# A change to a kernel

A Trainium2 kernel in raw Bass. Each change is traced through the code before it is run; then its result is given, and at the end why.

## The inputs

From the reference program:

~~~python
D_MODEL = 1024
BATCH = 1
SEQ = 256
DEPTH = 2
CHUNK = 64
Q_BLOCK = 128
ROPE_THETA = 500000.0
HEAD_DIM = 64
MLA_HEADS = 8
DIFF_HEADS = 4
FOX_HEADS = 4
D_MIX = (MLA_HEADS + DIFF_HEADS + FOX_HEADS) * HEAD_DIM
MLA_Q_RANK = 384
MLA_KV_RANK = 256
MLA_NOPE = 64
MLA_ROPE = 32
MLA_V = HEAD_DIM
DIFF_QK = HEAD_DIM // 2
DIFF_V = HEAD_DIM
DIFF_ROT = DIFF_QK // 4
DIFF_W = DIFF_HEADS * HEAD_DIM
FOX_W = FOX_HEADS * HEAD_DIM
IN_SPLITS = (MLA_Q_RANK, MLA_KV_RANK, MLA_ROPE,
             DIFF_W, DIFF_W, DIFF_W,
             FOX_W, FOX_W, FOX_W, FOX_HEADS)
IN_COLS = MLA_Q_RANK + MLA_KV_RANK + MLA_ROPE + 3 * DIFF_W + 3 * FOX_W + FOX_HEADS
N_EXPERTS = 16
N_GROUPS = 4
GROUP_SIZE = N_EXPERTS // N_GROUPS
TOP_K = 2
D_EXPERT = 512
DEEPNORM_ALPHA = (2 * DEPTH) ** 0.25
DEEPNORM_BETA = (8 * DEPTH) ** -0.25
LN_EPS = 1e-5
RMS_EPS = 1e-6
NEG_INF = -1e30
F32 = jnp.float32
D_FF = 2816
FFN_RESIDUAL = 0.5
SSD_HEADS = 16
SSD_HEAD_DIM = 64
SSD_GROUPS = 2
WINDOW = 128
def setup_inputs(seed=0):
    out = dict(first_inputs(seed))
    for name, value in second_inputs(seed + 1).items():
        if name != "x":
            out[name + "_2"] = value
    return out
def setup_inputs(seed=0):
    import zlib
    import numpy as np
    out = dict(_drawn_inputs(seed))
    spreads = {}
    factors = {'mla_q_norm_g': 8.0,
     'mla_kv_norm_g': 3.213,
     'diff_lam_k1': 3.323,
     'diff_subln_g': 2.715,
     'mem_norm_2': 7.332,
     'mem_knorm_2': 8.0,
     'ssd_conv_b_2': 3.858,
     'attn_bqkv_2': 4.569,
     'attn_qnorm_2': 7.84,
     'attn_knorm_2': 8.0,
     'attn_sinks_2': 18.825,
     'attn_bo_2': 4.142,
     'xattn_norm_2': 8.0,
     'xattn_qnorm_2': 8.0}
    for name, (base, spread) in spreads.items():
        noise = np.random.default_rng([zlib.crc32(name.encode()), seed]).standard_normal(out[name].shape)
        drawn = base * np.exp(spread * noise) if base else spread * noise
        out[name] = jnp.asarray(drawn.astype(out[name].dtype))
    for name, factor in factors.items():
        out[name] = (out[name] * factor).astype(out[name].dtype)
    return out
~~~

## The kernel

This version passes the check below. Parts that the changes do not touch are left out, as marked.

~~~python
from collections import Counter, namedtuple
from dataclasses import dataclass
from contextlib import ExitStack
import math
import numpy as np
import concourse.bass as bass
from concourse import mybir
F32 = mybir.dt.float32
F32R = mybir.dt.float32r
I32 = mybir.dt.int32
ACT = mybir.ActivationFunctionType
ALU = mybir.AluOpType
AXX = mybir.AxisListType.X
D, T, DEPTH, HD = 1024, 256, 2, 64
F, NE, FE = 2816, 16, 512
CW = 2048
# ... lines 17 to 21 left out
IN_PARTS = {"cq": 384, "ckv": 256, "kr": 32, "dq": 256, "dk": 256, "dv": 256, "fq": 256, "fk": 256, "fv": 256, "ff": 4}
IN_ORDER = ("dq", "dk", "dv", "fq", "fk", "fv", "ff", "kr", "cq", "ckv")
IN_COLS = sum(IN_PARTS.values())
# ... lines 25 to 66 left out
        at, i = 64 * (h % 2) + 32 * (h // 2 % 2), h // 4
# ... lines 68 to 78 left out
    at, out = 0, {}
# ... lines 80 to 101 left out
    at = 0
# ... lines 103 to 109 left out
def plan_moving(K, N, wide=512):
    out = []
    for n0 in range(0, N, wide):
        w = min(wide, N - n0)
        per = CW // w
# ... lines 115 to 118 left out
def pack_moving(W, wide=512):
    K, N = W.shape
# ... lines 121 to 163 left out
def pack_weights(i):
    out = {}
    for l in range(DEPTH):
        at, cols = 0, {}
# ... lines 168 to 173 stand in the diff
        out[f"uq{l}"] = pack_moving(i["mla_w_uq"][l])
        out[f"ukv{l}"] = pack_moving(i["mla_w_ukv"][l])
# ... lines 176 to 250 left out
    def tick(self, *keys, sem=None, by=1):
        sem = sem or self.name
        self.n[sem] += by
        for key in keys:
            self.K.at[key] = Mark(sem, self.n[sem])
        return self.K.sem[sem], by
# ... lines 257 to 259 left out
    def need(self, *keys):
        out = []
        for key in keys:
            if key is None or self.dry:
                continue
            if isinstance(key, list):
                out += self.need(*key)
                continue
            sem, value = key if isinstance(key, Mark) else self.K.at[key]
            if value > self.seen.get(sem, 0):
                self.seen[sem] = value
                out.append((self.K.sem[sem], value))
        return out
# ... lines 273 to 285 left out
        after = Counter(c.n)
# ... lines 287 to 329 left out
def mixed(main, side, places):
    at = 0
    for place in places:
        while at < place:
            next(main)
            at += 1
        next(side)
    run(side)
    run(main)
# ... lines 339 to 351 left out
def bc(ap, axis, n):
    ap = ap.unsqueeze(axis)
    shape = list(ap.shape)
    shape[axis] = n
    return ap.broadcast_to(shape)
# ... lines 357 to 360 left out
PAIRS = [(0, 1), (2, 3)]
# ... lines 362 to 369 left out
class Kernel:
# ... lines 371 to 386 left out
        self.maskr = sb("maskr", 640, F32R)
        self.identr = self.maskr[:, 0:128]
# ... lines 389 to 393 left out
        self.bank = [ctx.enter_context(nc.psum_tensor(f"bank{i}", [128, 512], F32)) for i in range(8)]
# ... lines 395 to 397 left out
        self.at = {}
        self.ident = self.c("ident")
        self.zto = self.c("zto")
        self.tri, self.ones = self.zto[:, 128:256], self.zto[:, 256:384]
        self.lam = self.small[:, 0:8]
# ... lines 403 to 427 left out
    def room(self, at, n, count=None):
        if count is None:
            return self.scr[:, at:at + n]
        return [self.scr[:, at + i * n:at + (i + 1) * n] for i in range(count)]
# ... lines 432 to 434 left out
        name, at, n = self.chunks[i]
# ... lines 436 to 472 left out
    def moving_pe(self, t, c, S, name, Kd, N, ready, free, src=None, turned=False, pairs=PAIRS, wide=512, quarters=None):
# ... lines 474 to 522 left out
    def pair_pe(self, t, c, S, name, f, bank, ready, free, turned=False):
# ... lines 524 to 560 left out
    def turn_pe(self, t, c, S, tag, src, kts, ready, free, b0=4, strip=None):
# ... lines 562 to 572 left out
    def turn_act(self, a, c, S, tag, kts, scale=None, free=None, hi=None, b0=4):
        hi = self.thi if hi is None else hi
        for n, k0 in enumerate(range(0, kts, 2)):
# ... lines 576 to 582 left out
            else:
                for j in range(kk):
                    a.activation(hi[:, (k0 + j) * T:(k0 + j + 1) * T], bank[:, j * T:(j + 1) * T], ACT.Copy,
                                 scale=self.vec(scale, k0 + j)).then_inc(*c.tick((S, tag, "hi", n)))
    def turn_dve(self, v, c, S, tag, kts, scale=None, free=None, hi=None, lo=None, b0=4):
# ... lines 588 to 605 left out
    def turned(S, tag, kts=8):
# ... lines 607 to 622 left out
        for tt in range(2):
# ... lines 624 to 628 left out
        for tt in range(2):
# ... lines 630 to 642 left out
        for tt in range(2):
# ... lines 644 to 667 left out
        for tt in range(2):
            self.rms_act(a, c, S, ("n", tt), src[tt], 1, D, ready[tt], 64 + 8 * tt, junk)
    def rms_x_dve(self, v, c, S, src, out):
        for tt in range(2):
# ... lines 672 to 677 left out
        for tt in range(2):
# ... lines 679 to 686 left out
    def heads_pe(self, t, c, S, tag, src, n, width, ready, banks, free):
        for m, part in enumerate(self.blocks(n)):
            bank = self.bank[banks[m % len(banks)]]
            for w in c.need(ready, (S, tag, "ev", m - len(banks)) if m >= len(banks) else free[m]):
                t.wait_ge(*w)
            for j, (i, tt) in enumerate(part):
                ins = t.transpose(bank[0:width, j * 128:(j + 1) * 128], src(tt, i), self.ident)
            ins.then_inc(*c.tick((S, tag, "tp", m)))
    def heads_act(self, a, c, S, tag, n, width, dst, banks, p0=0, free=None):
        for m, part in enumerate(self.blocks(n)):
            if m % 2 == 0:
                for w in c.need((S, tag, "tp", m), free):
                    a.wait_ge(*w)
                i0 = part[0][0] * T
                a.activation(dst[p0:p0 + width, i0:i0 + len(part) * 128],
                             self.bank[banks[m % len(banks)]][0:width, :len(part) * 128], ACT.Copy).then_inc(
                    *c.tick((S, tag, "ev", m)))
    def heads_dve(self, v, c, S, tag, n, width, dst, banks, p0=0, free=None):
        for m, part in enumerate(self.blocks(n)):
            if m % 2:
                for w in c.need((S, tag, "tp", m), free):
                    v.wait_ge(*w)
                i0 = part[0][0] * T
                v.tensor_copy(dst[p0:p0 + width, i0:i0 + len(part) * 128],
                              self.bank[banks[m % len(banks)]][0:width, :len(part) * 128]).then_inc(
# ... lines 712 to 717 stand in the diff
            for p in range(4):
                order.append((u, p))
                yield
            order.append((u, 4))
        order = []
        interleave([one(u) for u in range(n)], 2)
        return order
    def attention_pe(self, t, c, S, units, ready, free, sc, pt, lean=False, order=None):
# ... lines 726 to 737 stand in the diff
                        hb = min(per, H - j)
                        t.matmul(bank[:, :hb * nk], self.identr, bc(unit["mask"], 1, hb), start=True, stop=False)
                    m = unit["scores"](t, bank[:, (j % per) * nk:(j % per + 1) * nk], unit["heads"][j],
                                       j % per == per - 1 or j == H - 1)
                m.then_inc(*c.tick((S, "scores", u)))
            elif p == 3:
                for n in range(H * nt // 4):
                    prior = [(S, "pt", w, n) for w in range(u) if units[w]["nb"] > n][-1:]
                    for w in c.need((S, "exp", u), prior or free[2]):
                        t.wait_ge(*w)
                    for q in range(4):
                        at = (4 * n + q) * 128
                        m = t.transpose(self.bank[4 + n][:, q * 128:(q + 1) * 128], sc[u % 2][:, at:at + 128], self.ident)
                    m.then_inc(*c.tick((S, "pT", u, n)))
            elif p == 4:
                hp = 512 // dv
                for i in range((H + hp - 1) // hp):
                    hb = min(hp, H - i * hp)
                    if lean:
                        bank, prior = self.bank[PAIRS[u % 2][i]], None
                    else:
                        bank = self.bank[6 + (u + i) % 2]
                        prior = [(S, "o", u - 1), (S, "o", u - 2) if u > 1 else None] if u else free[3]
                    for w in c.need([(S, "pt", u, n) for n in range(H * nt // 4)], prior):
                        t.wait_ge(*w)
                    for j in range(i * hp, i * hp + hb):
                        for k in range(nt):
                            m = t.matmul(bank[:, (j - i * hp) * dv:(j - i * hp + 1) * dv],
                                         pt[u % 2][:, (j * nt + k) * 128:(j * nt + k + 1) * 128],
                                         unit["v"](j, k), start=(k == 0), stop=(k == nt - 1))
                    m.then_inc(*c.tick((S, "pv", u, i)))
            yield
    def attention_dve(self, v, c, S, units, pt, st2=None, lean=False, order=None):
# ... lines 771 to 777 stand in the diff
                for i in range((H + per - 1) // per):
                    hb = min(per, H - i * per)
                    for w in c.need((S, "scores", u), (S, "o", u - 2) if u > 1 else None):
# ... lines 781 to 785 left out
                if "shift" in unit:
                    v.scalar_tensor_tensor(m, m, scale, unit["shift"], ALU.mult, ALU.add).then_inc(*c.tick())
                    for w in c.need(c.last):
                        v.wait_ge(*w)
                    v.tensor_tensor(b, unit["shift"], m, ALU.subtract).then_inc(*c.tick((S, "bias", u)))
                elif "sink" in unit:
                    v.scalar_tensor_tensor(r3(m, H // 2), r3(m, H // 2), scale, unit["sink"], ALU.mult, ALU.max).then_inc(
# ... lines 793 to 795 left out
                    v.tensor_tensor(r3(x, H // 2), unit["sink"], r3(m, H // 2), ALU.subtract).then_inc(*c.tick())
                    v.tensor_scalar(b, m, -1.0, None, ALU.mult).then_inc(*c.tick((S, "bias", u)))
                else:
                    v.tensor_scalar(b, m, -scale, None, ALU.mult).then_inc(*c.tick((S, "bias", u)))
            elif p == 3:
# ... lines 801 to 807 left out
                if "lam" in unit:
                    for w in c.need(c.last):
                        v.wait_ge(*w)
                    v.tensor_scalar(s[:, 1:H:2], s[:, 1:H:2], unit["lam"], None, ALU.mult).then_inc(*c.tick())
# ... lines 812 to 816 left out
            elif p == 4:
                hp = 512 // dv
                for i in range((H + hp - 1) // hp):
# ... lines 820 to 824 left out
                    if "lam" in unit:
# ... lines 826 to 829 left out
                        v.tensor_tensor(r3(unit["out"], dv), o8[:, 0:hb:2, :], o8[:, 1:hb:2, :], ALU.subtract).then_inc(
# ... lines 831 to 834 left out
                    else:
                        v.tensor_tensor(r3(unit["out"], dv)[:, i * hp:i * hp + hb, :], ps, rr, ALU.mult).then_inc(
                            *c.tick((S, "o", u)))
            yield
    def attention_act(self, a, c, S, units, sc, pt, order=None):
# ... lines 840 to 846 stand in the diff
                for j in range(H):
                    for w in c.need((S, "bias", u), [(S, "pT", u - 2, n) for n in range(units[u - 2]["nb"])] if u > 1 else None):
# ... lines 849 to 854 left out
            elif p == 3:
                for w in c.need((S, "pT", u, 0), (S, "o", u - 2) if u > 1 else None):
                    a.wait_ge(*w)
                a.activation(pt[u % 2][:, 0:512], self.bank[4][:, :], ACT.Copy).then_inc(*c.tick((S, "pt", u, 0)))
            yield
    def gated_pe(self, t, c, S, name, plan, ready, turned, free4, free0, aside=None, quad=False):
# ... lines 861 to 897 left out
    def gated_act(self, a, c, S, name, plan, at, gate=False, aside=None, quad=False, factor=None):
# ... lines 899 to 916 left out
    def gated_pool(self, g, c, S, plan, at, gate, aside=None):
# ... lines 918 to 925 left out
    def gated_dve(self, v, c, S, name, plan, at, gate=False, aside=None, quad=False, factor=None):
# ... lines 927 to 939 left out
                        v.tensor_copy(factor.row, self.bank[0][:, :T]).then_inc(*c.tick((S, "row")))
# ... lines 941 to 955 left out
    def add_dve(self, v, c, S, name, pair_turn, bias=None, split=True):
# ... lines 957 to 961 left out
        for tt in range(2):
# ... lines 963 to 975 left out
    def xs(S):
        return [(S, "x", 0), (S, "x", 1)]
    def half_squares_act(self, a, c, S, before, junk):
        for tt in range(2):
# ... lines 980 to 997 left out
        for tt in range(2):
# ... lines 999 to 1007 left out
        for tt in range(2):
# ... lines 1009 to 1029 left out
        for tt in range(2):
# ... lines 1031 to 1036 left out
        xs = self.mixer_rooms()["y"]
        for tt in range(2):
# ... lines 1039 to 1051 left out
    def mixer_rooms(self):
        q_at = 2 * IN_COLS
        at = q_at + 4096
        proj = self.room(0, IN_COLS, 2)
# ... lines 1056 to 1062 stand in the diff
        R["o_mla"] = self.room(q_at, 512, 2)
        R["o_diff"] = [self.gb_[:, 1152 + 256 * tt:1408 + 256 * tt] for tt in range(2)]
        R["o_fox"] = [self.col(proj, tt, "fq") for tt in range(2)]
        return R
    @staticmethod
    def col(proj, tt, n):
        return proj[tt][:, IN_AT[n]:IN_AT[n] + IN_PARTS[n]]
    def mixer_units(self, l, S):
        R = self.mixer_rooms()
# ... lines 1072 to 1106 stand in the diff
    PLAN = [(0, 0), None, (0, 1), (1, 0), None, (0, 2), (1, 1), None, (0, 3), (1, 2), None, (0, 4), (1, 3), None, (1, 4), None,
            (2, 0), None, (2, 1), (3, 0), None, (2, 2), (3, 1), None,
            (2, 3), None, (3, 2), (2, 4), None, (3, 3), (4, 0), None, (4, 1), None, None, (3, 4), (4, 2), (4, 3), None,
# ... lines 1110 to 1113 left out
        for tt in range(2):
            self.rms_act(a, c, S, ("dn", tt), o[tt], 4, 64, (S, "o", 2), 80 + 8 * tt, self.gb_[:, 1088:1152])
    def diff_means_dve(self, v, c, S):
        for tt in range(2):
            self.rms_dve(v, c, S, ("dn", tt), 4, 64, 1e-6, 80 + 8 * tt)
    def diff_pow(self, g, c, S):
        for tt in range(2):
            self.rms_pool(g, c, S, ("dn", tt), 4, 80 + 8 * tt)
    def diff_scaled_dve(self, v, c, l, S, o):
        lam_init = 0.8 - 0.6 * math.exp(-0.3 * l)
        for tt in range(2):
# ... lines 1125 to 1127 left out
            v.tensor_tensor(x, x, bc(self.st[:, col + 4:col + 8], 2, 64), ALU.mult).then_inc(*c.tick())
# ... lines 1129 to 1132 left out
    def mixer_pe(self, t, c, l):
        S, (before, ln, src) = f"mix{l}", self.before_mixer(l)
        R = self.mixer_rooms()
        proj, q, kf = R["proj"], R["q"], R["kf"]
        col = lambda tt, i: self.col(proj, tt, i)
        wi_a, wi_b, wi_c, uq, ukv, wo_b, wo_a = (f"{n}{l}" for n in ("wi_a", "wi_b", "wi_c", "uq", "ukv", "wo_b", "wo_a"))
        ev = lambda name, turn: [(S, name, "ev", turn, tt) for tt in range(2)]
        for w in c.need("const" if l == 0 else joined(before)):
            t.wait_ge(*w)
        self.ln_turn_pe(t, c, S, "x", before, src, [None] * 4)
# ... lines 1143 to 1162 stand in the diff
            t.matmul(self.bank[6][:, 0:4], self.tri, lf[0], start=True, stop=True)
            t.matmul(self.bank[6][:, 4:8], self.ones, lf[0], start=True, stop=False)
            t.matmul(self.bank[6][:, 4:8], self.tri, lf[1], start=False, stop=True).then_inc(*c.tick((S, "cums")))
# ... lines 1166 to 1182 left out
            self.turn_pe(t, c, S, "ob", None, 4, [(S, "dn", 0), (S, "dn", 1), (S, "o", 4)], self.heads(S, "hk", 8)[2:], b0=6,
                         strip=lambda tt, k: R["o_diff" if k < 2 else "o_fox"][tt][:, k % 2 * 128:k % 2 * 128 + 128])
# ... lines 1185 to 1191 stand in the diff
        wo = self.moving_pe(t, c, S, wo_a, 512, D, self.turned(S, "oa", 4), [[(S, "o", 6)] * 2, [(S, "o", 7)] * 2], turned=True,
                            quarters=512)
# ... lines 1194 to 1197 left out
        for tt in range(2):
# ... lines 1199 to 1205 left out
        for tt in range(2):
# ... lines 1207 to 1209 left out
    def mixer_act(self, a, c, l):
        S, (before, ln, src) = f"mix{l}", self.before_mixer(l)
        R = self.mixer_rooms()
        proj, q, kf, qT, kT = (R[n] for n in ("proj", "q", "kf", "qT", "kT"))
        wi_a, wi_b, wi_c, uq, ukv, wo_b, wo_a = (f"{n}{l}" for n in ("wi_a", "wi_b", "wi_c", "uq", "ukv", "wo_b", "wo_a"))
# ... lines 1215 to 1217 left out
        for n in range(4):
# ... lines 1219 to 1225 left out
            a.activation(self.thi[:, n * 512:(n + 1) * 512], xT[n // 2][:, n % 2 * 512:n % 2 * 512 + 512], ACT.Copy).then_inc(
                *c.tick((S, "x", "hi", n)))
        if l == 0:
            for w in c.need("masks"):
                a.wait_ge(*w)
            a.activation(self.maskr[:, :], self.room(2 * D, 640), ACT.Copy).then_inc(*c.tick())
        def proj_in(name, n_cols, c0):
            for turn, n0, w, full in self.pieces(c, name, D, n_cols):
                self.split_act(a, c)
                if full:
                    for x in c.need((S, name, "mm", turn, 0)):
                        a.wait_ge(*x)
                    a.activation(proj[0][:, c0 + n0:c0 + n0 + w], self.bank[(6 if c0 else PAIRS[turn][0])][:, :w],
                                 ACT.Copy).then_inc(*c.tick((S, name, "ev", turn, 0)))
# ... lines 1240 to 1244 left out
        for i, _ in enumerate(proj_in(wi_a, 1024, 0)):
            if i == 0:
                for w in c.need((S, "lam0")):
                    a.wait_ge(*w)
                a.activation(self.lam[:, 0:2], self.lam[:, 0:2], ACT.Exp).then_inc(*c.tick((S, "lam1")))
                if l == 0:
# ... lines 1251 to 1253 left out
                    a.activation(self.sin, att[:, 128:168], ACT.Sin).then_inc(*c.tick("sin"))
                    for w in c.need((S, "angle2")):
# ... lines 1256 to 1271 stand in the diff
            a.activation(both, both, ACT.Abs).then_inc(*c.tick())
            for w in c.need(c.last):
                a.wait_ge(*w)
            a.activation(both, both, ACT.Exp, scale=-1.0).then_inc(*c.tick())
# ... lines 1276 to 1284 left out
            for turn, n0, w, full in self.pieces(c, uq, 384, 768):
                self.split_act(a, c)
                for tt in range(2):
                    for x in c.need((S, uq, "mm", turn, tt)):
                        a.wait_ge(*x)
                    a.activation(q[tt][:, n0:n0 + w], self.bank[6 + tt][:, :w], ACT.Copy).then_inc(*c.tick((S, uq, "ev", turn, tt)))
# ... lines 1291 to 1293 left out
            for turn, n0, w, full in self.pieces(c, ukv, 256, 1024):
                self.split_act(a, c)
                for tt in range(2):
                    h0 = n0 // 128
                    for x in c.need((S, ukv, "mm", turn, tt), (S, "kroped")):
                        a.wait_ge(*x)
                    a.activation(r3(kf[tt], 96)[:, h0:h0 + 4, 0:64], r3(self.bank[6 + tt][:, :w], 128)[:, :, 0:64],
                                 ACT.Copy).then_inc(*c.tick((S, ukv, "k", turn, tt)))
# ... lines 1302 to 1349 left out
        for tt in range(2):
# ... lines 1351 to 1380 left out
    def mixer_dve(self, v, c, l):
        S, (before, ln, src) = f"mix{l}", self.before_mixer(l)
        R = self.mixer_rooms()
        proj, q, kf, vv, qT, kT, y = (R[n] for n in ("proj", "q", "kf", "v", "qT", "kT", "y"))
        col = lambda tt, i: self.col(proj, tt, i)
        row = lambda n: self.row("mla", n)
        wi_a, wi_b, wi_c, uq, ukv, wo_b, wo_a = (f"{n}{l}" for n in ("wi_a", "wi_b", "wi_c", "uq", "ukv", "wo_b", "wo_a"))
# ... lines 1388 to 1422 left out
        for i, _ in enumerate(proj_in(wi_a, 1024, 0)):
            if i == 0:
                lam, prod = self.lam, R["att"][3][:, 0:64]
# ... lines 1426 to 1431 left out
                v.tensor_reduce(lam[:, 0:2], r3(prod, 32), AXX, ALU.add).then_inc(*c.tick((S, "lam0")))
                for w in c.need((S, "lam1")):
                    v.wait_ge(*w)
                v.tensor_tensor(lam[:, 2:3], lam[:, 0:1], lam[:, 1:2], ALU.subtract).then_inc(*c.tick())
                for w in c.need(c.last):
                    v.wait_ge(*w)
                v.tensor_scalar(lam[:, 2:3], lam[:, 2:3], lam_init, None, ALU.add).then_inc(*c.tick())
                if l == 0:
                    self.rotations_dve(v, c, S, R["att"][2])
            if i == 1:
                for tt in range(2):
                    _, _, cd, sd = rot[tt]
# ... lines 1444 to 1453 stand in the diff
            for i, _ in enumerate(proj_in(wi_b, 1024, 1024)):
                if i == 0:
                    self.ln_x(v, c, before, src, 1, "ln_in" if l == 0 else (before, "ln"))
                if i == 3:
# ... lines 1458 to 1461 left out
                    for w in c.need(c.last):
                        v.wait_ge(*w)
# ... lines 1464 to 1471 stand in the diff
                for w in c.need((S, "lln")):
                    v.wait_ge(*w)
# ... lines 1474 to 1476 left out
                for tt in range(2):
                    v.tensor_scalar(r3(R["lb"][tt], 128), bc(lf[tt], 2, 128), -8.0, None, ALU.mult).then_inc(*c.tick((S, "lb")))
# ... lines 1479 to 1482 left out
            v.tensor_copy(self.st[:, 8:16], self.bank[6][:, 0:8]).then_inc(*c.tick((S, "cum")))
            self.turn_dve(v, c, S, "q", 3, hi=self.ahi, lo=self.alo, b0=6)
            scaled(1, "ckv", "kvg", 72)
            for tt in range(2):
# ... lines 1487 to 1490 left out
                v.tensor_copy(r3(kf[tt], 96)[:, :, 64:96], bc(col(tt, "kr"), 1, 8)).then_inc(*c.tick((S, "kroped")))
# ... lines 1492 to 1497 left out
            for turn, n0, w, full in self.pieces(c, ukv, 256, 1024):
# ... lines 1499 to 1504 left out
                for tt in range(2):
                    h0 = n0 // 128
# ... lines 1507 to 1557 left out
        S = f"mix{l}"
        R = self.mixer_rooms()
        for i, at in ((0, 64), (1, 72)):
# ... lines 1561 to 1570 left out
        v.tensor_scalar(st[:, 16:17], st[:, 12:13], st[:, 15:16], -1.0, ALU.mult, ALU.mult).then_inc(*c.tick((S, "shift", tt)))
# ... lines 1572 to 1575 left out
        a.activation(src[tt], src[tt], ACT.Identity, bias=st[:, 16:17], scale=st[:, 15:16]).then_inc(
            *c.tick((S, "scaled", tt)))
    def router_gains_dve(self, v, c, l):
        S, R = f"moe{l}", self.moe_rooms(l)
# ... lines 1580 to 1586 left out
        S, R = f"moe{l}", self.moe_rooms(l)
# ... lines 1588 to 1593 left out
        S, R = f"moe{l}", self.moe_rooms(l)
# ... lines 1595 to 1600 left out
        S, M = f"moe{l}", f"mix{l}"
# ... lines 1602 to 1613 left out
        S, R = f"moe{l}", self.moe_rooms(l)
        for w in c.need((S, "yT", "tp", n)):
            e.wait_ge(*w)
        dst, src = R["xT"][:, n * 512:(n + 1) * 512], self.bank[4 + n][:, :]
# ... lines 1618 to 1622 left out
        S, R, M = f"moe{l}", self.moe_rooms(l), f"mix{l}"
# ... lines 1624 to 1632 left out
        R = {"es": self.room(0, 2048), "xT": self.room(2048, 8 * T), "mm": self.room(4096, D, 2)}
# ... lines 1634 to 1655 left out
        S, R = f"moe{l}", self.moe_rooms(l)
# ... lines 1657 to 1672 left out
        S, R = f"moe{l}", self.moe_rooms(l)
# ... lines 1674 to 1677 left out
        for tt in range(2):
# ... lines 1679 to 1702 left out
        S, R = f"moe{l}", self.moe_rooms(l)
# ... lines 1704 to 1728 left out
        S, R = f"moe{l}", self.moe_rooms(l)
# ... lines 1730 to 1745 left out
        for tt in range(2):
# ... lines 1747 to 1756 left out
        b4, pairs = r3(bi, 4), R["pairs"]
# ... lines 1758 to 1769 left out
        for tt in range(2):
# ... lines 1771 to 1780 left out
        place, cnt, bk = self.st[:, 0:2], g3[:, 8:9], self.bank[2]
# ... lines 1782 to 1793 left out
        v.tensor_reduce(place, r3(g4[:, 0:8], 4), AXX, ALU.add).then_inc(*c.tick((S, "place")))
# ... lines 1795 to 1809 left out
        for tt in range(2):
# ... lines 1811 to 1830 left out
        S, R = f"moe{l}", self.moe_rooms(l)
# ... lines 1832 to 1842 left out
        S, R = f"moe{l}", self.moe_rooms(l)
# ... lines 1844 to 1873 left out
        S, R = f"moe{l}", self.moe_rooms(l)
# ... lines 1875 to 1877 left out
        for tt in range(2):
# ... lines 1879 to 1892 left out
        S, R = f"moe{l}", self.moe_rooms(l)
# ... lines 1894 to 1897 left out
        S, R = f"moe{l}", self.moe_rooms(l)
# ... lines 1899 to 1911 left out
        for tt in range(2):
# ... lines 1913 to 1922 left out
        S, R = f"moe{l}", self.moe_rooms(l)
# ... lines 1924 to 1929 left out
        S, R = f"moe{l}", self.moe_rooms(l)
# ... lines 1931 to 1947 left out
        for tt in range(2):
# ... lines 1949 to 2018 left out
        S, R = f"moe{l}", self.moe_rooms(l)
# ... lines 2020 to 2056 left out
        S, R = f"moe{l}", self.moe_rooms(l)
# ... lines 2058 to 2125 left out
        for tt in range(2):
# ... lines 2127 to 2131 left out
    FFN = {"ffn10": ("ffn1_norm0", "moe1"), "ffn20": ("ffn2_norm0", "cross0"),
# ... lines 2133 to 2144 left out
        gain, before = self.FFN[S]
        free = self.freed(before)
# ... lines 2147 to 2173 left out
        gain, before = self.FFN[S]
# ... lines 2175 to 2192 left out
        gain, before = self.FFN[S]
# ... lines 2194 to 2215 left out
        for tt in range(2):
# ... lines 2217 to 2246 left out
        S, before, wq, wo = f"cross{l}", ("ssd", "swa")[l], f"xwq{l}", f"xwo{l}"
        q, qT, P, pt = self.cross_rooms()
        free = self.freed(before)
        self.raw_turn_pe(t, c, S, before, free[4:])
        n_lo = self.turned(S, "n")
        def heads(n):
            self.heads_pe(t, c, S, ("h", n), lambda tt, i: q[tt][:, (4 * n + i) * 128:(4 * n + i + 1) * 128], 4, 128,
                          [(S, wq, "ev", n, tt) for tt in range(2)], (4 + 2 * n, 5 + 2 * n), n_lo[2 * n:2 * n + 2])
# ... lines 2255 to 2258 left out
        for tt in range(2):
# ... lines 2260 to 2268 left out
        for tt in range(2):
# ... lines 2270 to 2276 left out
        for tt in range(2):
# ... lines 2278 to 2290 left out
    def cross_act(self, a, c, l):
        S, before, wq, wo = f"cross{l}", ("ssd", "swa")[l], f"xwq{l}", f"xwo{l}"
        q, qT, P, pt = self.cross_rooms()
# ... lines 2294 to 2299 left out
        def heads(n):
            for w in c.need((S, ("h", n), "tp", 0)):
                a.wait_ge(*w)
            for i in range(2):
                a.activation(qT[:, (4 * n + i) * T:(4 * n + i + 1) * T], self.bank[4 + 2 * n][:, i * T:(i + 1) * T], ACT.Copy,
                             scale=self.vec(f"xqn{l}", i)).then_inc(*c.tick((S, ("h", n), "ev", 0)))
        for i, (turn, n0, w, full) in enumerate(self.pieces(c, wq, D, D)):
            self.split_act(a, c)
            if full:
                for tt in range(2):
                    for x in c.need((S, wq, "mm", turn, tt), (S, ("n", tt), "r")):
                        a.wait_ge(*x)
                    a.activation(q[tt][:, n0:n0 + w], self.bank[PAIRS[turn % 2][tt]][:, :w], ACT.Copy,
                                 scale=self.rstd(tt)).then_inc(
# ... lines 2314 to 2320 left out
        for tt in range(2):
# ... lines 2322 to 2329 left out
        for tt in range(2):
# ... lines 2331 to 2336 left out
    def cross_dve(self, v, c, l):
        S, before, wq, wo = f"cross{l}", ("ssd", "swa")[l], f"xwq{l}", f"xwo{l}"
        q, qT, P, pt = self.cross_rooms()
# ... lines 2340 to 2343 left out
        def heads(n):
            for w in c.need((S, ("h", n), "tp", 1)):
                v.wait_ge(*w)
            for i in range(2):
                v.tensor_scalar(qT[:, (4 * n + 2 + i) * T:(4 * n + 3 + i) * T], self.bank[5 + 2 * n][:, i * T:(i + 1) * T],
                                self.vec(f"xqn{l}", i), None, ALU.mult).then_inc(*c.tick((S, ("h", n), "ev", 1)))
# ... lines 2350 to 2357 left out
        for tt in range(2):
# ... lines 2359 to 2367 left out
        for tt in range(2):
# ... lines 2369 to 2377 left out
        for tt in range(2):
# ... lines 2379 to 2386 left out
        S = f"cross{l}"
# ... lines 2388 to 2393 left out
        R = {"qkv": self.room(0, 1536, 2), "raw": self.room(3072, 1536), "junk": self.room(3072, 64),
             "att": self.room(6144, D, 4)}
        fixed = self.round_room(4608, 1536)
        R["fixed"], R["window"], R["aliq"], R["alik"] = fixed, fixed[:, 0:256], fixed[:, 256:512], fixed[:, 512:1536]
        at = 6144 + 4096
# ... lines 2399 to 2405 left out
    def swa_units(self):
        R = self.swa_rooms()
        qkv, o = R["qkv"], R["o"]
# ... lines 2409 to 2415 stand in the diff
                    for j in range(per):
                        for b in range(2):
                            h = heads[b * per + j]
                            p0 = 64 * (h % 2)
                            if x is R["aliq"]:
                                x0, y0 = h // 2 % 2 * 128, h // 4 * T + 256 - nk
                            else:
                                x0, y0 = h // 2 * T + tt * 128, h // 4 * T
                            m = t.matmul(banks[b][:, j * nk:(j + 1) * nk], x[p0:p0 + 64, x0:x0 + 128],
                                         y[p0:p0 + 64, y0:y0 + nk], start=False, stop=(x is R["ql"] and j == per - 1))
                return m
            return f
        units = []
        for half in range(2):
            for tt, h0, n in ((0, 8 * half, 8), (1, 8 * half, 4), (1, 8 * half + 4, 4)):
                units.append(dict(
                    ready=[self.turned("swa", f"q{half}", 4), self.turned("swa", "k", 4), ("swa", "fixed")],
                    tt=tt, heads=[*range(h0, h0 + n, 2), *range(h0 + 1, h0 + n, 2)], nk=128 * (tt + 1), nb=n * (tt + 1) // 4, dv=64, scale=0.125,
                    banked=scores(tt), sink=even_odd(self.row("swa", "sink")[:, h0:h0 + n], 1)[:, :, :, 0],
# ... lines 2435 to 2445 left out
        at, H, col = self.SWA[n]
        return self.swa_rooms()["qkv"][tt][:, at:at + 64 * H], H, col + 32 * tt
    def swa_pe(self, t, c):
        S, before = "swa", "ffn11"
        R = self.swa_rooms()
        qkv, att, o, kd = R["qkv"], R["att"], R["o"], R["kd"]
        free = self.freed(before)
        ev = lambda name, turn: [(S, name, "ev", turn, tt) for tt in range(2)]
        qn = lambda n: [(S, "qn", n, tt) for tt in range(2)]
        two = [(6, 7)]
# ... lines 2456 to 2481 left out
    def swa_act(self, a, c):
        S, before = "swa", "ffn11"
# ... lines 2484 to 2526 left out
    def swa_dve(self, v, c):
        S, before = "swa", "ffn11"
# ... lines 2529 to 2643 left out
    def ssd_pe(self, t, c):
# ... lines 2645 to 2653 left out
        U = [(S, "U", f) for f in (2, 3, 4, 5)]
# ... lines 2655 to 3228 left out
~~~

## The check

Each version is built for the chip and then run in the instruction-level simulator with its race detector on. The run must end, and the outputs must be finite and agree with the reference within bounds. A version can fail by a data race, a semaphore race, a deadlock, NaN or inf, wrong values, a read of memory that it has not written, or a refusal by the build. The simulator fills memory that was never written with NaN and refuses most reads of bytes that still belong to an earlier tile.

## Change 1, to the kernel above

~~~diff
--- before.py
+++ after.py
@@ -168,6 +168,10 @@
         for n, w in IN_PARTS.items():
             cols[n] = i["w_in"][l][:, at:at + w]
             at += w
+        for n in ("dq", "dk"):
+            cols[n] = cols[n].reshape(D, 4, 2, 32).transpose(0, 2, 1, 3).reshape(D, 256)
+        for n in ("fq", "fk"):
+            cols[n] = cols[n].reshape(D, 2, 2, 64).transpose(0, 2, 1, 3).reshape(D, 256)
         w_in = np.concatenate([cols[n] for n in IN_ORDER], axis=1)
         out[f"wi_a{l}"], out[f"wi_b{l}"] = pack_moving(w_in[:, :1024]), pack_moving(w_in[:, 1024:2048])
         out[f"wi_c{l}"] = pack_moving(w_in[:, 2048:])
@@ -712,6 +716,22 @@
                     *c.tick((S, tag, "ev", m)))
     def heads(self, S, tag, n):
         return [(S, tag, "ev", m) for m in range(len(self.blocks(n)))]
+    def strips_pe(self, t, c, S, tag, src, bank, ready, free):
+        for w in c.need(ready, free):
+            t.wait_ge(*w)
+        for s in range(2):
+            for tt in range(2):
+                m = t.transpose(self.bank[bank][:, s * T + tt * 128:s * T + tt * 128 + 128],
+                                src(tt)[:, s * 128:(s + 1) * 128], self.ident)
+        m.then_inc(*c.tick((S, tag, "tp")))
+    def strips_act(self, a, c, S, tag, dst, bank, free=None):
+        for w in c.need((S, tag, "tp"), free):
+            a.wait_ge(*w)
+        a.activation(dst[:, 0:2 * T], self.bank[bank][:, :], ACT.Copy).then_inc(*c.tick((S, tag, "ev")))
+    def strips_dve(self, v, c, S, tag, dst, bank, free=None):
+        for w in c.need((S, tag, "tp"), free):
+            v.wait_ge(*w)
+        v.tensor_copy(dst[:, 0:2 * T], self.bank[bank][:, :]).then_inc(*c.tick((S, tag, "ev")))
     @staticmethod
     def parts(n):
         def one(u):
@@ -726,12 +746,12 @@
         for u, p in order or self.parts(len(units)):
             unit = units[u]
             H, nk = len(unit["heads"]), unit["nk"]
-            per, nt, dv = 512 // nk, nk // 128, unit["dv"]
+            per, nt, dv = unit.get("per", 512 // nk), nk // 128, unit["dv"]
             if p == 0:
                 for w in c.need(unit.get("ready", ready), (S, "o" if lean else "exp", u - 2) if u > 1 else free[u]):
                     t.wait_ge(*w)
                 if "banked" in unit:
-                    m = unit["banked"](t, [self.bank[b] for b in PAIRS[u % 2]], unit["heads"])
+                    m = unit["banked"](t, c, [self.bank[b] for b in PAIRS[u % 2]], unit["heads"])
                 for j in range(H if "scores" in unit else 0):
                     bank = self.bank[PAIRS[u % 2][j // per]]
                     if "mask" in unit and j % per == 0:
@@ -771,7 +791,7 @@
         for u, p in order or self.parts(len(units)):
             unit = units[u]
             H, nk = len(unit["heads"]), unit["nk"]
-            per, nt, dv, scale = 512 // nk, nk // 128, unit["dv"], unit["scale"]
+            per, nt, dv, scale = unit.get("per", 512 // nk), nk // 128, unit["dv"], unit["scale"]
             c0 = 96 + 80 * (u % 2)
             m, s, x, b = (self.st[:, c0 + 16 * i:c0 + 16 * i + H] for i in range(4))
             if p == 1:
@@ -840,7 +860,7 @@
         for u, p in order or self.parts(len(units)):
             unit = units[u]
             H, nk, scale = len(unit["heads"]), unit["nk"], unit["scale"]
-            per, nt = 512 // nk, nk // 128
+            per, nt = unit.get("per", 512 // nk), nk // 128
             c0 = 96 + 80 * (u % 2)
             s, x, b = (self.st[:, c0 + 16 * i:c0 + 16 * i + H] for i in (1, 2, 3))
             if p == 2:
@@ -1056,7 +1076,7 @@
         R = {"proj": proj, "q": self.room(q_at, 768, 2), "kf": self.room(q_at + 1536, 768, 2),
              "v": self.room(q_at + 3072, 512, 2), "att": self.room(at, 1024, 4),
              "qT": self.room(at + 4096, 8 * T), "kT": self.room(at + 6144, 8 * T),
-             "fqT": self.room(at + 8192, 4 * T), "fkT": self.room(at + 9216, 4 * T), "y": self.room(at + 8192, D, 2)}
+             "fqT": self.room(at + 8192, 2 * T), "fkT": self.room(at + 9216, 2 * T), "y": self.room(at + 8192, D, 2)}
         R["rt"] = [R["att"][1][:, 0:512], R["att"][1][:, 512:1024]]
         R["rt_late"] = [self.gb_[:, 1664:1920], self.room(at + 10240, 256)]
         R["lb"] = [proj[tt][:, 0:512] for tt in range(2)]
@@ -1072,35 +1092,54 @@
         qT, kT, fqT, fkT, lb = (R[n] for n in ("qT", "kT", "fqT", "fkT", "lb"))
         col = lambda tt, i: self.col(R["proj"], tt, i)
         cum = [self.st[:, 8:12], self.st[:, 12:16]]
-        def unit(tt, heads, out, m, kT_, qT_, p0, p1, **kw):
+        def unit(tt, heads, out, m, kT_, qT_, place, **kw):
             nk = 128 * (tt + 1)
             two = 2 if "lam" in kw else 1
             h0, ng = heads[0] // two, len(heads) // two
+            def score(t, out, h, last):
+                p0, p1, at = place(h)
+                return t.matmul(out, qT_[p0:p1, at + tt * 128:at + tt * 128 + 128], kT_[p0:p1, at:at + nk],
+                                start=False, stop=last)
+            def paired(t, c, banks, heads):
+                per = 512 // nk
+                for j0 in range(0, per, 2):
+                    for b in range(2):
+                        t.matmul(banks[b][:, j0 * nk:(j0 + 2) * nk], self.identr, bc(self.maskr[:, m + 256 - nk:m + 256], 1, 2),
+                                 start=True, stop=False)
+                    for w in c.need(c.last) if j0 else ():
+                        t.wait_ge(*w)
+                    for j in (j0, j0 + 1):
+                        for b in range(2):
+                            x = score(t, banks[b][:, j * nk:(j + 1) * nk], heads[b * per + j], j == j0 + 1)
+                    if j0 + 2 < per:
+                        x.then_inc(*c.tick())
+                return x
             def scores(t, out, h, last):
                 fox = kw.get("fox")
-                m = t.matmul(out, qT_[p0:p1, h * T + tt * 128:h * T + tt * 128 + 128], kT_[p0:p1, h * T:h * T + nk],
-                             start=False, stop=last and not fox)
+                m = score(t, out, h, last and not fox)
                 if fox:
                     m = t.matmul(out, lb[0][:, h * 128:(h + 1) * 128], self.zto[:, 128:128 + nk], start=False,
                                  stop=last and tt == 0)
                     if tt:
                         m = t.matmul(out, lb[1][:, h * 128:(h + 1) * 128], self.zto[:, 0:256], start=False, stop=last)
                 return m
-            return dict(tt=tt, heads=heads, nk=nk, nb=len(heads) * (tt + 1) // 4, dv=64, scores=scores,
-                        mask=self.maskr[:, m + 256 - nk:m + 256], out=out[tt][:, h0 * 64:(h0 + ng) * 64], **kw)
+            return dict(tt=tt, heads=heads, nk=nk, nb=len(heads) * (tt + 1) // 4, dv=64,
+                        **({"banked": paired} if "lam" in kw else {"scores": scores}), mask=self.maskr[:, m + 256 - nk:m + 256], out=out[tt][:, h0 * 64:(h0 + ng) * 64], **kw)
         def vals(src, h0, two=1):
             return lambda j, k: src(k)[:, (h0 + j // two) * 64:(h0 + j // two + 1) * 64]
         units = []
         for tt, hs in ((0, range(8)), (1, range(4)), (1, range(4, 8))):
-            units.append(unit(tt, list(hs), R["o_diff"], 128, kT, qT, 96, 128, scale=32 ** -0.5, lam=self.lam[:, 2:3],
-                              ready=[self.heads(S, "dq", 8), self.heads(S, "dk", 8)],
+            units.append(unit(tt, list(hs), R["o_diff"], 128, kT, qT,
+                              lambda h: (32 * (h // 2), 32 * (h // 2) + 32, h % 2 * T), scale=32 ** -0.5, lam=self.lam[:, 2:3],
+                              ready=[(S, "dq", "ev"), (S, "dk", "ev")],
                               v=vals(lambda k: col(k, "dv"), hs[0] // 2, 2)))
         for tt in (0, 1):
-            units.append(unit(tt, list(range(4)), R["o_fox"], 384, fkT, fqT, 0, 64, scale=0.125, shift=cum[tt], fox=True,
-                              ready=[self.heads(S, "fq", 4), self.heads(S, "fk", 4), (S, "cum"), (S, "lb")],
+            units.append(unit(tt, list(range(4)), R["o_fox"], 384, fkT, fqT,
+                              lambda h: (64 * (h // 2), 64 * (h // 2) + 64, h % 2 * T), per=2, scale=0.125, shift=cum[tt], fox=True,
+                              ready=[(S, "fq", "ev"), (S, "fk", "ev"), (S, "cum"), (S, "lb")],
                               v=vals(lambda k: col(k, "fv"), 0)))
         for tt, hs in ((0, range(8)), (1, range(4)), (1, range(4, 8))):
-            units.append(unit(tt, list(hs), R["o_mla"], 128, kT, qT, 0, 96, scale=96 ** -0.5,
+            units.append(unit(tt, list(hs), R["o_mla"], 128, kT, qT, lambda h: (0, 96, h * T), scale=96 ** -0.5,
                               ready=[self.heads(S, "hq", 8), self.heads(S, "hk", 8)],
                               v=vals(lambda k: R["v"][k], hs[0])))
         return units
@@ -1143,20 +1182,15 @@
         x = self.turned(S, "x")
         for i, _ in enumerate(self.moving_pe(t, c, S, wi_a, D, 1024, x, [(None, None)] * 2, turned=True)):
             if i == 2:
-                self.heads_pe(t, c, S, "dq", lambda tt, h: col(tt, "dq")[:, h * 32:(h + 1) * 32], 8, 32, (S, "roped"),
-                              (4, 5, 6, 7), x)
-            if i == 3:
-                self.heads_pe(t, c, S, "dk", lambda tt, h: col(tt, "dk")[:, h * 32:(h + 1) * 32], 8, 32, (S, "roped"),
-                              (4, 5, 6, 7), self.heads(S, "dq", 8))
-        dk, two = self.heads(S, "dk", 8), [(6, 7)]
+                self.strips_pe(t, c, S, "dq", lambda tt: col(tt, "dq"), 4, (S, "roped"), x)
+                self.strips_pe(t, c, S, "dk", lambda tt: col(tt, "dk"), 5, (S, "roped"), None)
+        two = [(6, 7)]
         def side():
-            yield from self.moving_pe(t, c, S, wi_b, D, 1024, x, [dk[2:4]], pairs=two)
-            self.heads_pe(t, c, S, "fq", lambda tt, h: col(tt, "fq")[:, h * 64:(h + 1) * 64], 4, 64, ev(wi_a, 1),
-                          (6, 7), ev(wi_b, 1))
-            self.heads_pe(t, c, S, "fk", lambda tt, h: col(tt, "fk")[:, h * 64:(h + 1) * 64], 4, 64, ev(wi_b, 0),
-                          (6, 7), self.heads(S, "fq", 4))
-            yield
-            yield from self.moving_pe(t, c, S, wi_c, D, IN_COLS - 2048, x, [self.heads(S, "fk", 4)], pairs=two)
+            yield from self.moving_pe(t, c, S, wi_b, D, 1024, x, [[x[3], x[3]]], pairs=two)
+            self.strips_pe(t, c, S, "fq", lambda tt: col(tt, "fq"), 6, ev(wi_a, 1), ev(wi_b, 1)[0:1])
+            self.strips_pe(t, c, S, "fk", lambda tt: col(tt, "fk"), 7, ev(wi_b, 0), ev(wi_b, 1)[1:2])
+            yield
+            yield from self.moving_pe(t, c, S, wi_c, D, IN_COLS - 2048, x, [[(S, "fq", "ev"), (S, "fk", "ev")]], pairs=two)
             for w in c.need((S, "lf"), ev(wi_c, 0)):
                 t.wait_ge(*w)
             lf = [self.st[:, 0:4], self.st[:, 4:8]]
@@ -1185,7 +1219,8 @@
             yield
             ob = self.turned(S, "ob", 4)
             yield from self.moving_pe(t, c, S, wo_b, 512, D, ob, [ob], (self.thi[:, 4 * T:], self.tlo[:, 4 * T:]), pairs=two, quarters=0)
-        mixed(self.attention_pe(t, c, S, self.mixer_units(l, S), None, [ev(wi_a, 0), ev(wi_a, 1), dk[0:2]],
+        mixed(self.attention_pe(t, c, S, self.mixer_units(l, S), None, [ev(wi_a, 0), ev(wi_a, 1),
+                                                                                [(S, "dq", "ev"), (S, "dk", "ev")]],
                                 R["att"][0:2], R["att"][2:4], lean=True, order=self.ORDER), side(), self.BESIDE)
         c.end((S, "att"))
         self.turn_pe(t, c, S, "oa", lambda tt: R["o_mla"][tt], 4, (S, "o", 7), ev(wo_b, 1), b0=6)
@@ -1256,16 +1291,13 @@
                         a.wait_ge(*w)
                     a.activation(self.cos, att[:, 0:40], ACT.Sin).then_inc(*c.tick("cos"))
             if i == 2:
-                self.heads_act(a, c, S, "dq", 8, 32, qT, (4, 5, 6, 7), p0=96)
-            if i == 3:
-                self.heads_act(a, c, S, "dk", 8, 32, kT, (4, 5, 6, 7), p0=96)
+                self.strips_act(a, c, S, "dq", qT, 4)
         def side():
             for i, _ in enumerate(proj_in(wi_b, 1024, 1024)):
                 if i == 3:
                     squares(0, "cq", 384, [lambda tt: (S, wi_b, "ev", 1, tt)], 64)
                 yield
-            self.heads_act(a, c, S, "fq", 4, 64, R["fqT"], (6, 7), free=self.xs(before))
-            self.heads_act(a, c, S, "fk", 4, 64, R["fkT"], (6, 7))
+            self.strips_act(a, c, S, "fq", R["fqT"], 6, free=self.xs(before))
             both = self.st[:, 0:8]
             for w in c.need((S, "lmin")):
                 a.wait_ge(*w)
@@ -1444,10 +1476,8 @@
                     self.rope(v, c, R["rt"], r3(col(tt, "dq"), 32)[:, :, 0:8], 8, 4, cd, sd, ["cos", "sin", (S, wi_a, "ev", 0, 0)])
                     self.rope(v, c, R["rt"], r3(col(tt, "dk"), 32)[:, :, 0:8], 8, 4, cd, sd, None, (S, "roped"))
             if i == 2:
-                self.heads_dve(v, c, S, "dq", 8, 32, qT, (4, 5, 6, 7), p0=96)
+                self.strips_dve(v, c, S, "dk", kT, 5)
                 self.ln_x(v, c, before, src, 0, "ln_in" if l == 0 else (before, "ln"))
-            if i == 3:
-                self.heads_dve(v, c, S, "dk", 8, 32, kT, (4, 5, 6, 7), p0=96)
         def side():
             lf = [self.st[:, 0:4], self.st[:, 4:8]]
             both, tmp = self.st[:, 0:8], self.st[:, 16:24]
@@ -1464,8 +1494,7 @@
                     v.tensor_scalar(tmp, both, 0.0, None, ALU.min).then_inc(*c.tick((S, "lmin")))
                     means(0, 384, 64)
                 yield
-            self.heads_dve(v, c, S, "fq", 4, 64, R["fqT"], (6, 7))
-            self.heads_dve(v, c, S, "fk", 4, 64, R["fkT"], (6, 7))
+            self.strips_dve(v, c, S, "fk", R["fkT"], 7)
             scaled(0, "cq", "qg", 64)
             yield
             for _ in proj_in(wi_c, IN_COLS - 2048, 2048):
@@ -2409,7 +2438,7 @@
         def scores(tt):
             nk = 128 * (tt + 1)
             per = 512 // nk
-            def f(t, banks, heads):
+            def f(t, c, banks, heads):
                 for b in range(2):
                     t.matmul(banks[b][:, :], self.identr, bc(R["window"][:, 256 - nk:256], 1, per), start=True, stop=False)
                 for x, y in ((R["aliq"], R["alik"]), (R["qh"], self.ahi), (R["qh"], self.alo), (R["ql"], self.ahi)):
~~~

### Trace

1. Inventory in diff order.
   - `pack_weights` permutes the dq, dk (32-wide heads) and fq, fk (64-wide heads) columns of `w_in`.
   - `strips_pe/act/dve` are new: four 128x128 transposes into one bank, then one [128,512] evacuation.
   - `attention_pe/dve/act` take `per` from the unit, and `banked` gains `c`.
   - `fqT`, `fkT` shrink to 2T columns.
   - `mixer_units`: `place`, `score`, `paired`; diff operands now sit at partitions 0..127, columns 0..511 of qT/kT; fox gets `per=2`.
   - `mixer_pe/act/dve`: dq in bank 4 (ACT), dk in bank 5 (DVE), fq in bank 6 (ACT), fk in bank 7 (DVE); new frees for wi_b, wi_c and attention.
   - swa's `f` gains `c`.

2. Does the permutation match `place`? `reshape(D, 4, 2, 32).transpose(0, 2, 1, 3)` sends head h=2a+b to position 4b+a. Strip s=b then holds it at partition 32a. `place` gives 32*(h//2) and column h%2*T. Head 0: (0, 0). Head 3: partition 32, column 256. Head 7: partition 96, column 256. For fox, head 2 goes to position 1, which is strip 0 at partition 64; `place(2)` gives 64..128, column 0. `strips_pe` writes at `s * T + tt * 128`, so tokens are contiguous. Rope uses `r3(col(tt, "dq"), 32)[:, :, 0:8]` with one cos/sin over all heads, so head order is irrelevant there. dv and fv stay unpermuted and are read by the original h. These agree.

3. `paired`, unit 0: nk=128, per=4, heads 0..7. At j0=0 masks start columns 0:256 of both banks. Then come head 0 (rows 0) in bank 0, head 4 (rows 64) in bank 1, head 1 (rows 0) in bank 0, head 5 (rows 64) in bank 1. The last matmul ticks. At j0=2 `c.need(c.last)` waits, masks start 256:512, then heads 2, 3 (rows 32) use bank 0 and 6, 7 (rows 96) use bank 1.
   Could different row tiles meet in one bank? The Trainium skill's tensor-engine page says matmuls complete in program order, so the wait on the j=1, b=1 matmul covers everything before it. Inside each half, a bank sees one partial row tile.
   Does the second `start=True` spoil the first half? On the PSUM page it clears bits of the whole bank, not data; heads 0 and 1 have finished accumulating by then. The data survive.
   The final `x` gets only the `scores` tick, because `if j0 + 2 < per` bars a second increment.

4. Units 1 and 2: nk=256, per=2, so one j0 trip. Unit 2 places heads 4, 5 (rows 64) in one bank and 6, 7 (rows 96) in the other. Operands start at 0, 32, 64 or 96 with 32 rows, which are legal tile positions. `m` inside `paired` is the mask offset and is never assigned there, so the closure is sound.

5. Fox tt=0: per=2, H=4. Heads 0, 1 fill 256 columns of the first bank (rows 0..63), heads 2, 3 the second (rows 64..127). The mask covers hb=2 heads. Full-height `lb` matmuls lie between partial ones, but all share row groups with them. DVE and ACT use the same `per`; their reading lines are left out. The second bank of pair 1 was last used by unit 1; `(S, "o", u - 2)` at u=3 covers its readers. `nb` stays 1.

6. Banks 4 and 5. The dq strip waits `(S, "roped")` and all of `x`; dk follows on the same engine with `x` already seen. The first pT writes to banks 4 and 5 take `free[2]` = dq ev and dk ev. wi_b's free is `[[x[3], x[3]]]`: is x[2], for bank 6, missing? The PE waited on the whole list `x` at the dq strip, so nothing is open.

7. Banks 6 and 7. fq waits ev(wi_a,1), since its columns are 768..1023, and the tt=0 ev of wi_b turn 1, which is bank 6. fk waits ev(wi_b,0), with columns 1024..1279, and the tt=1 ev, bank 7. wi_c then waits fq ev for bank 6 and fk ev for bank 7. Each bank's last reader is named.

8. Removed waits on DVE: `lb` overwrites proj columns 0..511, the dq and dk sources. `strips_dve` for dk waits `(S, "dk", "tp")`, ticked after the dq transposes on the PE. That closes it. fkT at 17736..18247 lies inside y[1]; DVE runs `ln_x(..., 1)` in wi_b's i==0 body before the fk strip, and `ln_x` itself waits on `c.last` after its multiply has read y[1]. ACT's fq write keeps `free=self.xs(before)`.

9. The most serious question: qT and kT now hold diff data in partitions 0..95, where hq and hk later write `qT[0:96, ...]`. Formerly diff stayed at 96..127. Can ACT's hq block 0 (columns 0..511) overwrite it before unit 2's scores read it? `heads_act` waits `(S, "hq", "tp", 0)`. In PLAN, six `None` side steps precede (2, 0): four wi_b pieces (1024 columns, two pieces per 512), the fq/fk step, then wi_c (164 columns, one piece). hq reads `q`, evacuated from uq (two pieces, after wi_c), so its transposes are issued after (2, 0). With in-order completion, the tp increment implies unit 0..2 scores are done. hk follows ukv, later still. The write-after-write is ordered too: dq ev and dk ev, then scores, then tp, then the new write. The hq call lines themselves are left out.

10. Deadlock check. DVE at i==2 waits for dk tp; the PE issues it at its own i==2, needing `roped` from DVE's i==1. ACT waits for dq tp likewise. DVE's fk wait depends on wi_b evacuations already issued earlier on ACT and DVE. No cycle appears.

11. Interface. swa's `f` has the new `c`; `attention_pe` passes it. The variable `dk` vanished from `mixer_pe`; no printed line still uses it. Diff units carry `mask` without `scores`; the loop runs `H if "scores" in unit else 0`, so zero trips. Rows read in qT and kT are written in full by the strips.

12. Forecast: a pass. The riskiest new access is hq/hk reusing partitions 0..95 of qT/kT, closed by the wait on `(S, tag, "tp", m)` with PE order after (2, 0). The remaining doubt is the omitted lines and the row-tile ordering in shared banks.

Verdict before the run: it passes the check (chance of passing: 82 in 100).

### Result

The version passed the check. It also gave the right result on a Trainium2 chip.

## Why change 1 passed

A near version failed with a data race:

~~~text
PsumBankConflict: PSUM bank conflict (core 0): PE WRITE(bank0) and the earlier PE WRITE(bank0) both use PSUM bank 0, partitions 0-31, and nothing orders them: the earlier instruction is PE instruction #125 and engine PE is only synchronized with PE instructions through #96. PSUM collision: two Tensor Engine matmuls from different row tiles (stationary operands at SBUF partitions 0 and 32, tiling mode 32x128) write the same PSUM bank quadrant (partitions 0-127 and 0-127) without ordering. The PE array runs different row tiles of one tiling mode concurrently; on trn2 this is NRT error 1004 (PSUM_COLLISION) at 4 or more fp32 columns per matmul and silently wrong sums at 1-2 columns.
[cut]
~~~

From that version to this one (the hunks that bear on the fault; 4 others are left out):

~~~diff
--- before.py
+++ after.py
@@ -745,10 +747,10 @@
             unit = units[u]
             H, nk = len(unit["heads"]), unit["nk"]
-            per, nt, dv = 512 // nk, nk // 128, unit["dv"]
+            per, nt, dv = unit.get("per", 512 // nk), nk // 128, unit["dv"]
             if p == 0:
                 for w in c.need(unit.get("ready", ready), (S, "o" if lean else "exp", u - 2) if u > 1 else free[u]):
                     t.wait_ge(*w)
                 if "banked" in unit:
-                    m = unit["banked"](t, [self.bank[b] for b in PAIRS[u % 2]], unit["heads"])
+                    m = unit["banked"](t, c, [self.bank[b] for b in PAIRS[u % 2]], unit["heads"])
                 for j in range(H if "scores" in unit else 0):
                     bank = self.bank[PAIRS[u % 2][j // per]]
@@ -1099,5 +1101,5 @@
                 return t.matmul(out, qT_[p0:p1, at + tt * 128:at + tt * 128 + 128], kT_[p0:p1, at:at + nk],
                                 start=False, stop=last)
-            def paired(t, banks, heads):
+            def paired(t, c, banks, heads):
                 per = 512 // nk
                 for j0 in range(0, per, 2):
@@ -1105,7 +1107,11 @@
                         t.matmul(banks[b][:, j0 * nk:(j0 + 2) * nk], self.identr, bc(self.maskr[:, m + 256 - nk:m + 256], 1, 2),
                                  start=True, stop=False)
+                    for w in c.need(c.last) if j0 else ():
+                        t.wait_ge(*w)
                     for j in (j0, j0 + 1):
                         for b in range(2):
                             x = score(t, banks[b][:, j * nk:(j + 1) * nk], heads[b * per + j], j == j0 + 1)
+                    if j0 + 2 < per:
+                        x.then_inc(*c.tick())
                 return x
             def scores(t, out, h, last):
@@ -1130,5 +1136,5 @@
         for tt in (0, 1):
             units.append(unit(tt, list(range(4)), R["o_fox"], 384, fkT, fqT,
-                              lambda h: (64 * (h % 2), 64 * (h % 2) + 64, h // 2 * T), scale=0.125, shift=cum[tt], fox=True,
+                              lambda h: (64 * (h // 2), 64 * (h // 2) + 64, h % 2 * T), per=2, scale=0.125, shift=cum[tt], fox=True,
                               ready=[(S, "fq", "ev"), (S, "fk", "ev"), (S, "cum"), (S, "lb")],
                               v=vals(lambda k: col(k, "fv"), 0)))
~~~

The riskiest place is unit 0's `paired`: `nk` is 128, so each bank holds four heads. In bank 0, heads 0 and 1 sit on rows 0-31, heads 2 and 3 on rows 32-63. In bank 1, heads 4 and 5 use rows 64-95, heads 6 and 7 rows 96-127.

The rule comes from the message and the Trainium skill's PSUM page: two row tiles of one tiling mode must not write one bank quadrant unordered. Program order does not suffice, because the array runs different row tiles concurrently.

The near version lacked `for w in c.need(c.last) if j0 else ():` and `x.then_inc(*c.tick())`. Its message names bank 0, stationary partitions 0 and 32, mode 32x128, with PE synchronized only through #96. That fits unit 0, likely head 0 or 1 against head 2 or 3. The intervening mask matmuls gave no order the checker accepts. Now the first half's last score increments, and the PE waits before the second half's scores; matmuls complete in order, so bank 0's earlier scores are covered too.

Fox had a likely sibling, not reported: `64 * (h % 2)` put rows 0 and 64 in one bank. `per=2` with `h // 2` now gives each bank one row tile. The near version on a chip: not run.

The trace in hindsight. The forecast was right. Step 3 decided it, with steps 4 and 5 for the units holding one row tile per bank.

Step 3 is false in "At j0=2 `c.need(c.last)` waits, masks start 256:512": the two masks are issued first, the wait follows them, and only the scores come after it. So the claim that heads 0 and 1 have finished before the mask's `start=True` rests on in-order matmul completion, not on that wait.

Step 9 rested on left-out hq call lines and on unprinted side yields; step 5 on left-out reading lines. The pass settles both doubts for this version, and its chip result agrees.

To carry over. When matmul operands move to different partition strips, list which row tiles of one tiling mode write each PSUM bank quadrant, and require a semaphore wait or an explicit drain between two of them; program order or a full-height matmul between them did not satisfy the checker here.
